# A change to a kernel

A Trainium2 kernel in raw Bass. Each change is traced through the code before it is run; then its result is given, and at the end why.

## The inputs

From the reference program:

~~~python
D_MODEL = 1024
BATCH = 1
SEQ = 256
DEPTH = 1
N_HEADS = 8
N_KV_HEADS = 2
HEAD_DIM = 64
WINDOW = 128
BLOCK = 128
ATTN_Q = N_HEADS * HEAD_DIM
ATTN_KV = N_KV_HEADS * HEAD_DIM
N_BUCKETS = 32
MAX_EXACT = N_BUCKETS // 2
MAX_DISTANCE = 128
GM_WIDTH = 512
GM_GROUPS = 4
GM_GROUP_DIM = GM_WIDTH // GM_GROUPS
GM_CHUNK = 128
IN_WIDTH = ATTN_Q + 2 * ATTN_KV + 2 * GM_WIDTH + 2 * D_MODEL
N_GROUPS = 4
EXPERTS_PER_GROUP = 8
N_EXPERTS = N_GROUPS * EXPERTS_PER_GROUP
TOP_K = 2
D_EXPERT = 512
MOE_BLOCK = 128
EPS = 1e-6
NEG = -1e30
DEPTH_2 = 2
CHUNK = 64
CONV_CH = 512
CONV_WIDTH = 3
GLA_HEADS = 4
GLA_DK = 64
GLA_DV = 128
GLA_KW = GLA_HEADS * GLA_DK
GLA_VW = GLA_HEADS * GLA_DV
GATE_RANK = 16
GATE_NORMALIZER = 16.0
GATE_LOG_MIN = -1.0
MIX_WIDTH = CONV_CH + GLA_VW
IN_WIDTH_2 = 3 * CONV_CH + 2 * GLA_KW + 2 * GLA_VW + GATE_RANK
D_FF = 2816
N_EXPERTS_2 = 8
D_FF_EXPERT = 2816
N_DENSE = (DEPTH_2 + 1) // 2
N_MOE = DEPTH_2 // 2
LN_EPS = 1e-5
RMS_EPS = 1e-6
def setup_inputs(seed=0):
    out = dict(first_inputs(seed))
    for name, value in second_inputs(seed + 1).items():
        if name != "x":
            out[name + "_2"] = value
    return out
def setup_inputs(seed=0):
    import zlib
    import numpy as np
    out = dict(_drawn_inputs(seed))
    spreads = {}
    factors = {'sinks': 4.456,
     'gm_ln_g': 3.038,
     'gm_ln_b': 2.764,
     'b_router_g': 8.0,
     'b_router_e': 3.885,
     'gk_b_2': 7.548,
     'gla_norm_w_2': 5.591}
    for name, (base, spread) in spreads.items():
        noise = np.random.default_rng([zlib.crc32(name.encode()), seed]).standard_normal(out[name].shape)
        drawn = base * np.exp(spread * noise) if base else spread * noise
        out[name] = jnp.asarray(drawn.astype(out[name].dtype))
    for name, factor in factors.items():
        out[name] = (out[name] * factor).astype(out[name].dtype)
    return out
~~~

## The kernel

This version passes the check below. Parts that the changes do not touch are left out, as marked.

~~~python
from contextlib import ExitStack
import math
import numpy as np
import concourse.bass as bass
from concourse import mybir
F32 = mybir.dt.float32
I32 = mybir.dt.int32
ALU = mybir.AluOpType
ACT = mybir.ActivationFunctionType
AX = mybir.AxisListType.X
P = 128
HALF = 64
D = 1024
KD = D // P
T = 256
TT = T // P
CH = 512
# ... lines 18 to 20 left out
HEADS, HD, GROUP_HEADS = 8, 64, 4
# ... lines 22 to 30 left out
NE2 = 8
# ... lines 32 to 34 left out
FH = F2 // 2
TH = FH // P
KQ = KD // 2
QUARTER = KQ * FH
BANK_TILES = 6
PER_HALF = 4 * KQ + TH
def used_by(n, k):
    first = isinstance(n, int) and n == 0
    return n * PER_HALF + (k + 1 - (0 if first else TH))
# ... lines 44 to 48 left out
SIDE2 = (6, 7, 6, 7, 6, 7, 6, 7, 6)
GATE_BANK, UP_BANK, Y_BANK = 0, 2, 4
# ... lines 51 to 64 left out
class Count:
    def __init__(self, sem):
        self.sem, self.n = sem, 0
# ... lines 68 to 91 left out
def build(nc, a, out):
    with ExitStack() as ctx:
        def sb(name, shape, dt=F32):
            return ctx.enter_context(nc.sbuf_tensor(name, shape, dt))
        def sem(name):
            return ctx.enter_context(nc.semaphore(name))
# ... lines 98 to 103 left out
        arena = sb("arena", [P, 13824])
        ident = sb("ident", [P, P])
# ... lines 106 to 119 left out
        w_router2 = sb("w_router2", [P, KD, NE2])
# ... lines 121 to 135 left out
        gate_col = sb("gate_col", [P, KD])
# ... lines 137 to 202 left out
        y_slot = view(6144, D)
        pick = view(7168, TT, SL)
        pickw = view(7424, TT, SL)
        pickT = view(7680, TT, P)
        yT = view(7936, KD, CAP2)
        gated2 = view(0, TH * CAP2)
        hid2 = view(1024, TH * CAP2)
        x_rows = view(2048, KQ, CAP2)
        gate_sum, up_sum, dense_hid = view(0, TH, T), view(5120, TH, T), view(8576, TH, T)
        ada_w = view(3072, 2, KD, CH)
        ada_part = view(11264, 2, CH)
        first_part = view(3072, PARTS, CH)
        ps = ctx.enter_context(nc.psum_tensor("ps", [P, 8, CH], F32))
        ring_full = [sem(f"ring_full{i}") for i in range(SLOTS)]
        ring_free = sem("ring_free")
        part_step, part_read = sem("part_step"), sem("part_read")
        gate_row = [sem(f"gate_row{k}") for k in range(KQ)]
        up_row = [sem(f"up_row{k}") for k in range(KQ)]
# ... lines 221 to 226 stand in the diff
        PH = [{n: sem(f"{n}_{ph}") for n in ("gate_full", "up_full", "silu_done", "hid_ready", "y_free", "y_full",
                                             "side_full", "side_free", "pick_ready")}
              for ph in ("moe1", "ffn", "moe2")]
        ada_step, ada_cols, cleared = (sem(s) for s in ("ada_step", "ada_cols", "cleared"))
        x_summed, x_done, x_gained = sem("x_summed"), sem("x_done"), sem("x_gained")
        x_stats, tile_ready = sem("x_stats"), sem("tile_ready")
        ada_full = [sem(f"ada_full{i}") for i in range(2)]
        got_x, got_vec, got_pos, got_spatial, got_router, got_rows = (
            sem(s) for s in ("got_x", "got_vec", "got_pos", "got_spatial", "got_router", "got_rows"))
        got_layer, got_gains = sem("got_layer"), sem("got_gains")
        stored = sem("stored")
        consts_step, first_consts, masks_ready, consts_ready = (
            sem(s) for s in ("consts_step", "first_consts", "masks_ready", "consts_ready"))
        got_rel, got_sinks = sem("got_rel"), sem("got_sinks")
        dist_ready, reached_ready = sem("dist_ready"), sem("reached_ready")
        act_step = sem("act_step")
        quads_ready = sem("quads_ready")
# ... lines 244 to 247 left out
        S = {s: Count(sem(s)) for s in names}
        H = {s: c.sem for s, c in S.items()}
        silu_c, exps_done, sink_exp, gk_e, gk_l, router_exp = (
            sem(s) for s in ("silu_c", "exps_done", "sink_exp", "gk_e", "gk_l", "router_exp"))
# ... lines 252 to 261 left out
        GATE_AT, UP_AT, DOWN_AT = 0, QUARTER, 2 * QUARTER
        held_gate = flat[:, GATE_AT:UP_AT].rearrange("p (k n) -> p k n", k=KQ)
        held_up = flat[:, UP_AT:DOWN_AT].rearrange("p (k n) -> p k n", k=KQ)
        held_down = flat[:, DOWN_AT:DOWN_AT + TH * D].rearrange("p (f n) -> p f n", f=TH)
        START = None
        def side_op(i, k):
            if i is START:
                return k
            if isinstance(i, int) and i == 0:
                return {0: 2, 1: 3, 8: 4}[k]
            return i * len(SIDE2) + (k - 4)
        def bank_spans(cap):
            return [(f * cap, min(BANK_TILES, TH - f) * cap) for f in range(0, TH, BANK_TILES)]
        dense_spans = [(f, min(f + 2, TH)) for f in range(0, TH, 2)]
# ... lines 276 to 285 left out
        def _(sp):
# ... lines 287 to 313 left out
            def small(dst, src, got):
                sp.dma_start(dst, src, allow_slow_non_contiguous=True).then_inc(got, 16)
# ... lines 316 to 375 left out
            def load_quarter(w, e, v, q, at, place, full, n):
                for j in range(KQ):
                    if n is None:
                        left_by_ring(at + (j + 1) * FH)
                    else:
                        use = j + (at // QUARTER) * KQ
                        sp.wait_ge(piece_used, used_by(n, use) if q else used_by(n - 1, 2 * KQ + use))
# ... lines 383 to 386 left out
            def load_downs(e, v, n):
                for f in range(TH):
                    if n is None:
                        left_by_ring(DOWN_AT + (f + 1) * D)
                    else:
                        sp.wait_ge(piece_used, used_by(n - 1, 4 * KQ + f))
                    sp.dma_start(held_down[:, f, :], expert_rows(wd, e, v * FH, FH)[:, f, :]).then_inc(down_row[f], 16)
            load_quarters(0, 0, 0, None)
            load_downs(0, 0, None)
            for place, full, w, first in ((held_gate, gate_row, wg, 0), (held_up, up_row, wu, KQ)):
                for j in range(KQ):
                    sp.wait_ge(piece_used, first + j + 1)
# ... lines 399 to 401 left out
            with sp.Fori(1, NE2) as e:
# ... lines 403 to 408 left out
            load_downs(NE2 - 1, 1, 2 * NE2)
# ... lines 410 to 414 left out
        def _(pool):
# ... lines 416 to 421 left out
            const(pool.memset(ident[:, :], 0.0))
            const(pool.affine_select(out=ident[:, :], in_=ident[:, :], compare_op=ALU.not_equal, fill=1.0, base=0,
# ... lines 424 to 468 left out
            def clear(layer):
# ... lines 470 to 472 left out
                if layer == 0:
                    pool.memset(y_slot, 0.0).then_inc(cleared, 1)
                    pool.memset(pickT, 0.0).then_inc(cleared, 1)
# ... lines 476 to 486 left out
        def _(act):
            def load(dst, src, s):
                act.dma_start(dst, src, allow_slow_non_contiguous=True).then_inc(s, 16)
# ... lines 490 to 599 left out
            def second_experts():
# ... lines 601 to 603 left out
                with act.If(flag == 1):
                    def silu(used):
                        act.wait_ge(piece_used, used)
# ... lines 607 to 609 left out
                    def next_rows(c, up_used):
                        for k in range(KQ):
                            act.wait_ge(piece_used, up_used + k)
                            act.activation(x_rows[:, k, :], xT[:, c * KQ + k, 0:CAP2], ACT.Copy).then_inc(rows_ready, 1)
                    def new_rows(i):
                        act.wait_ge(q["side_free"], side_op(i, 0) + 1)
                        act.activation(x_rows, xT[:, 0:KQ, 0:CAP2], ACT.Copy).then_inc(rows_ready, KQ)
                        act.wait_ge(q["side_free"], side_op(i, 1) + 1)
                    act.wait_ge(q["side_free"], side_op(START, 1) + 1)
# ... lines 619 to 637 left out
            def tokens(spans):
                for t in range(TT):
                    for half in range(2):
                        bank = group()
                        dst, src = h_tok[:, t, half * CH:(half + 1) * CH], ps[:, bank, :]
                        if spans:
                            q = CH // KD
                            dst = h_tok[:, t, :].rearrange("p (k q) -> p q k", k=KD)[:, half * q:(half + 1) * q, :]
                            src = src.rearrange("p (q k) -> p q k", k=KD)
                        act.activation(dst, src, ACT.Copy).then_inc(a_free, 1)
# ... lines 648 to 694 left out
        def _(dve):
            nv, nf = [0], [0]
            def step(ins, name="dve_step", wait=True):
                c = S[name]
                c.n += 1
                ins.then_inc(c.sem, 1)
                if wait:
                    dve.wait_ge(c.sem, c.n)
# ... lines 703 to 905 left out
            def stats(v, t, i):
                at = 84 + 12 * t + 6 * i
                return dve.bn_stats(stat[:, at:at + 6], v[:, t, i * 512:(i + 1) * 512])
# ... lines 909 to 923 left out
            for t in range(TT):
                ins = stats(gv, t, 0)
# ... lines 926 to 971 left out
            for g in range(6):
# ... lines 973 to 975 left out
                step(dve.tensor_tensor(pg, pg, stat[:, 32 + st:32 + st + nh].unsqueeze(2)
                                       .to_broadcast([P, nh, CH // nh]), ALU.mult), "probs_ready", wait=False)
# ... lines 978 to 1001 left out
            def normed_sum(t, half, bank, gate):
                cols = slice(half * CH, (half + 1) * CH)
# ... lines 1004 to 1006 left out
                step(stats(x, t, half), wait=half == 1)
# ... lines 1008 to 1013 left out
            def first_max(dst, src, val, n, scratch, g):
                step(dve.tensor_reduce(val, src, AX, ALU.max))
                step(dve.tensor_tensor(dst, src, val.unsqueeze(2).to_broadcast([P, g, n]), ALU.is_equal))
                step(dve.tensor_tensor(dst, dst, rev[:, NE1 - n:NE1].unsqueeze(1).to_broadcast([P, g, n]), ALU.mult))
                step(dve.tensor_reduce(scratch, dst, AX, ALU.max))
                step(dve.tensor_tensor(dst, dst, scratch.unsqueeze(2).to_broadcast([P, g, n]), ALU.is_equal))
# ... lines 1020 to 1024 left out
            freed_wait(dve.tensor_tensor(logits, ps[:, b, 0:72].rearrange("p (a b) -> p a b", a=2),
                                         b_router[:, :].unsqueeze(1).to_broadcast([P, 2, 36]), ALU.add))
# ... lines 1027 to 1029 left out
            step(dve.tensor_tensor(r2(80, 4), logits[:, :, 0:4], gmax.unsqueeze(2).to_broadcast([P, 2, 4]), ALU.subtract),
                 "router_logits")
            step(dve.tensor_scalar(r2(88, 4), r2(72, 4), 1.0, 1e30, ALU.subtract, ALU.mult))
            scores, first, second = r2(160, NE1), r2(224, NE1), r2(0, NE1)
            step(dve.tensor_tensor(scores.rearrange("p t (g e) -> p t g e", g=NG),
                                   logits[:, :, NG:NG + NE1].rearrange("p t (g e) -> p t g e", g=NG),
                                   r2(88, 4).unsqueeze(3).to_broadcast([P, 2, NG, EG]), ALU.add))
# ... lines 1037 to 1043 left out
            top2(scores, first, second, m1, m2, sc2, NE1)
            step(dve.tensor_tensor(rt[:, 310:312], m2, m1, ALU.subtract), "router_logits", wait=False)
            step(dve.tensor_tensor(chosen_by[:, :, 0:NE1], first, second, ALU.add), "chosen_ready", wait=False)
# ... lines 1047 to 1052 left out
            step(dve.tensor_tensor(first, first, w1.unsqueeze(2).to_broadcast([P, 2, NE1]), ALU.mult))
            step(dve.tensor_tensor(second, second, w2.unsqueeze(2).to_broadcast([P, 2, NE1]), ALU.mult))
            step(dve.tensor_tensor(combine[:, :, 0:NE1], first, second, ALU.add))
# ... lines 1056 to 1083 left out
            def dense_product(q, i, per, j, unit, h):
                dve.wait_ge(q["silu_done"], i * per + (j + 1))
                dve.wait_ge(q["up_full"], i * per + (j + 1))
                dve.tensor_tensor(hid[:, unit % 2, h * 2 * T:(h + 1) * 2 * T], silu_g[:, j % 2, :], ps[:, 5, :], ALU.mult)\
                   .then_inc(q["hid_ready"], 1)
            def dense_sum(q, downs, e, weight):
                dve.wait_ge(*downs)
                for t in range(TT):
                    for half in range(2):
                        dst = tok[:, t, half * CH:(half + 1) * CH]
                        ins = dve.scalar_tensor_tensor(out=dst, in0=ps[:, 2 * t + half, :], scalar=weight(t),
                                                       in1=dst, op0=ALU.mult, op1=ALU.add)
                ins.then_inc(q["y_free"], 1)
                dve.wait_ge(q["y_free"], e + 1)
            def weight_of(e):
                return lambda t: combine[:, t, bass.ds(e, 1)]
            def side(q, banks, i, k):
                dve.wait_ge(q["side_full"], i * len(banks) + (len(banks) + k + 1))
                return banks[k]
            def side_free(q, banks, ins, i, k):
                ins.then_inc(q["side_free"], 1)
                dve.wait_ge(q["side_free"], i * len(banks) + (len(banks) + k + 1))
# ... lines 1106 to 1115 left out
            def dispatched(q, banks, i, k, width):
                for c in range(2):
                    b = side(q, banks, i, k + c)
                    side_free(q, banks, dve.tensor_copy(xT[:, 4 * c:4 * c + 4, 0:width],
                                                        ps[:, b, 0:4 * width].rearrange("p (a b) -> p a b", a=4)), i, k + c)
            def combined(q, banks, i, k, last=False):
                for c in range(4):
                    t, half = c // 2, c % 2
                    b = side(q, banks, i, k + c)
                    dst = x[:, t, half * CH:(half + 1) * CH]
                    side_free(q, banks, dve.tensor_tensor(dst, dst, ps[:, b, :], ALU.add), i, k + c)
                    if last:
                        ins = stats(x, t, half)
                if last:
                    ins.then_inc(x_stats, 1)
            def picked(q, banks, i, k, width):
                b = side(q, banks, i, k)
                side_free(q, banks, dve.tensor_copy(pickT[0:width, :, :], ps[0:width, b, 0:TT * P]
                                                    .rearrange("p (a b) -> p a b", a=TT)), i, k)
            def slot_product(q, i, per, j, n):
                dve.wait_ge(q["silu_done"], i * per + (j + 1))
                dve.wait_ge(q["up_full"], i * per + (j + 1))
                dve.tensor_tensor(hid[:, j % 2, 0:n], silu_g[:, j % 2, 0:n], ps[:, 7, 0:n], ALU.mult)\
                   .then_inc(q["hid_ready"], 1)
            def first_slots(q, cap):
                width = EPG1 * cap
                build_picks(q, 0, EPG1, cap)
                dve.memset(stat[:, 126:127], 0.0).then_inc(q["side_free"], 5)
                dispatched(q, SIDE1, -1, 5, width)
                dve.memset(stat[:, 127:128], 0.0).then_inc(q["y_free"], 1)
                with dve.Fori(0, NE1 // 2) as i:
                    slot_product(q, i, 2, 0, F1 // P * cap)
                    combined(q, SIDE1, i, 0)
# ... lines 1149 to 1153 left out
                    for half in range(2):
                        cols = slice(half * CH, (half + 1) * CH)
                        ins = dve.tensor_tensor(y_slot[0:width, cols], ps[0:width, 4 + half, :], gB[0:width, 1, cols], ALU.mult)
                    ins.then_inc(q["y_free"], 1)
                combined(q, SIDE1, NE1 // 2, 0)
            def gated_tok(q, n, summed):
                dve.wait_ge(q["y_free"], n)
# ... lines 1161 to 1165 left out
            def first_all(q):
                per = 2 * F1 // FU
                for j in range(4):
                    dve.wait_ge(q["side_full"], j + 1)
                    dve.tensor_copy(hT[:, 2 * j:2 * j + 2, :], ps[:, j, :].rearrange("p (k n) -> p k n", k=2))\
                       .then_inc(q["side_free"], 1)
# ... lines 1172 to 1194 left out
            def second_weights():
# ... lines 1196 to 1200 left out
                step(dve.tensor_tensor(r2(160, 8), r2(160, 8), w1.unsqueeze(2).to_broadcast([P, 2, 8]), ALU.mult))
                step(dve.tensor_tensor(r2(176, 8), r2(176, 8), w2.unsqueeze(2).to_broadcast([P, 2, 8]), ALU.mult))
# ... lines 1203 to 1207 left out
            def second_slots(q, cap):
# ... lines 1209 to 1214 left out
                    ins.then_inc(q["pick_ready"], 1)
                def clear(bank, done):
                    for b, (_, n) in enumerate(bank_spans(cap)):
                        ins = dve.memset(ps[:, bank + b, 0:n], 0.0)
                    ins.then_inc(done, 1)
                def gates_taken(n):
                    dve.wait_ge(q["silu_done"], n + 1)
                    clear(GATE_BANK, gate_clear)
                def product(used):
                    dve.wait_ge(piece_used, used)
                    for b, (at, n) in enumerate(bank_spans(cap)):
                        dve.tensor_tensor(hid2[:, at:at + n], gated2[:, at:at + n], ps[:, UP_BANK + b, 0:n], ALU.mult)\
                           .then_inc(q["hid_ready"], 1)
# ... lines 1228 to 1239 stand in the diff
                    dve.memset(ps[:, Y_BANK:Y_BANK + 2, 0:4 * cap], 0.0).then_inc(y_clear, 1)
# ... lines 1241 to 1268 stand in the diff
                    taken(dve.tensor_copy(pickT[0:cap, :, :], ps[0:cap, SIDE2[8], 0:TT * P]
                                          .rearrange("p (a b) -> p a b", a=TT)), n)
                clear(GATE_BANK, gate_clear)
                clear(UP_BANK, q["up_full"])
                dve.wait_ge(q["side_full"], 1)
                dve.tensor_copy(x_rows, ps[:, SIDE2[0], 0:KQ * cap].rearrange("p (a b) -> p a b", a=KQ))\
                   .then_inc(rows_ready, KQ)
                moved(START)
                clear_y()
                second_weights()
                build_pickw(0)
                gained_x()
                second_pick(1, cap)
# ... lines 1282 to 1284 left out
                gates_taken(1)
                moved(0)
                product(used_by(1, PER_HALF - 1))
                up_taken(1)
                weighted(0)
                build_pickw(1)
                with dve.Fori(1, NE2) as i:
                    second_pick(i + 1, cap)
                    gates_taken(i * 2)
                    product(used_by(i * 2, PER_HALF - 1))
                    up_taken(i * 2)
                    y_taken(i - 1)
                    clear_y()
                    gates_taken(i * 2 + 1)
# ... lines 1299 to 1314 stand in the diff
                    for j, (lo, hi) in enumerate(dense_spans):
                        k = (2 * kk + which) * len(dense_spans) + j
                        dve.wait_ge(sum_full, n * (4 * len(dense_spans)) + (k + 1))
                        src = ps[:, 4 + which, 0:(hi - lo) * T].rearrange("p (a b) -> p a b", b=T)
                        if kk == 0:
                            ins = dve.tensor_copy(rows[:, lo:hi, :], src)
                        else:
                            ins = dve.tensor_tensor(rows[:, lo:hi, :], rows[:, lo:hi, :], src, ALU.add)
                        ins.then_inc(sum_free, 1)
                        dve.wait_ge(sum_free, n * (4 * len(dense_spans)) + (k + 1))
                def half_in(n):
                    for kk in range(2):
                        summed(gate_sum, n, kk, 0)
                        summed(up_sum, n, kk, 1)
                    dve.wait_ge(q["silu_done"], n + 1)
                def half_product(n):
                    dve.tensor_tensor(dense_hid, gate_sum, up_sum, ALU.mult).then_inc(q["hid_ready"], 1)
                    dve.wait_ge(q["hid_ready"], n + 1)
# ... lines 1333 to 1335 left out
                dve.wait_ge(piece_used, used_by(1, PER_HALF - 1))
                half_product(1)
                with dve.Fori(1, NE2) as i:
                    half_in(i * 2)
                    dense_sum(q, (piece_used, used_by(i * 2, PER_HALF - 1)), i - 1, weight_of(i - 1))
                    half_product(i * 2)
                    half_in(i * 2 + 1)
                    dve.wait_ge(piece_used, used_by(i * 2 + 1, PER_HALF - 1))
                    half_product(i * 2 + 1)
                dense_sum(q, (piece_used, used_by(2 * NE2, PER_HALF - 1 - 4 * KQ)), NE2 - 1, weight_of(NE2 - 1))
                gated_tok(q, NE2, x_done)
                for t in range(TT):
                    for half in range(2):
                        ins = stats(x, t, half)
                ins.then_inc(x_stats, 1)
# ... lines 1351 to 1356 left out
            def last_norm():
                dve.wait_ge(x_stats, 1)
# ... lines 1359 to 1387 left out
            for layer in range(2):
# ... lines 1389 to 1404 left out
                for dst in (q2T, k2T, k_tok):
                    b = group()
                    freed_wait(dve.tensor_copy(dst, bank2(b)))
                b = group()
                dve.wait_ge(got_layer, 64 * (layer + 1))
                freed_wait(dve.tensor_tensor(gk, bank2(b), gkbB[:, :].unsqueeze(1).to_broadcast([P, 2, T]), ALU.add))
# ... lines 1411 to 1428 left out
                for par in range(2):
                    b = group()
                    freed_wait(dve.tensor_tensor(scT[:, par, :, :], bank4(b),
                                                 chunk_triu[:, :].unsqueeze(1).to_broadcast([P, 4, P]), ALU.mult))
# ... lines 1433 to 1475 left out
                step(dve.tensor_tensor(sg8, sg8, glnB[:, :].unsqueeze(1).to_broadcast([P, TT * GH, DV]), ALU.mult))
                step(dve.tensor_tensor(o_tok, o_tok, sg_tok, ALU.mult))
                for t in range(TT):
                    step(dve.tensor_tensor(o8[:, GH * t:GH * t + GH, :], o8[:, GH * t:GH * t + GH, :],
                                           stat[:, 8 + GH * t:8 + GH * t + GH].unsqueeze(2).to_broadcast([P, GH, DV]),
# ... lines 1481 to 1505 left out
                if layer == 0:
# ... lines 1507 to 1514 left out
                    for t in range(TT):
                        for half in range(2):
                            dve.wait_ge(PH[1]["y_full"], 2 * t + half + 1)
                            normed_sum(t, half, 2 * t + half, 1)
                            if t == half == 0:
                                dve.wait_ge(ada_cols, ADA_CHUNKS)
                                step(dve.tensor_tensor(modT[:, 2, :], ps[:, 6, 0:48], colB[:, 48:96], ALU.add))
                                dve.memset(stat[:, 122:123], 0.0).then_inc(PH[1]["y_free"], 1)
                                modulation(colC[:, 3, :], colC[:, 4, :], SC1, SH1, 2)
                        normed_tile(t)
                else:
                    assert rows_got + 32 == ROWS_LN2
                    rows_got += 32
                    step(dve.tensor_scalar(gate_col[:, :], sec(G2, 2), 1.0, None, ALU.add))
                    b = group()
                    freed_wait(dve.tensor_copy(r2(0, 8), ps[:, b, 0:16].rearrange("p (a b) -> p a b", a=2)))
                    top2(r2(0, 8), r2(160, 8), r2(176, 8), m1, m2, sc2, NE2)
                    step(dve.tensor_tensor(rt[:, 16:18], m2, m1, ALU.subtract), wait=False)
                    step(dve.memset(rt[:, 18:32], 0.0), "router_logits", wait=False)
                    step(dve.tensor_tensor(chosen_by[:, :, 0:NE2], r2(160, 8), r2(176, 8), ALU.add), "chosen_ready",
                         wait=False)
                    slots(1, NE2, CAP2, EPG2)
# ... lines 1537 to 1542 left out
        def _(pe):
# ... lines 1544 to 1547 left out
            def mm(*args, **kw):
                ins = pe.matmul(*args, **kw)
                if owed[0]:
                    ins.then_inc(owed_to[0], owed[0])
                    owed[0] = 0
                    return None
                return ins
            def tr(*args):
                ins = pe.transpose(*args)
                if owed[0]:
                    ins.then_inc(owed_to[0], owed[0])
                    owed[0] = 0
                    return None
                return ins
# ... lines 1562 to 1574 left out
            def keep_busy(n, scalar_bank=False):
# ... lines 1576 to 1581 left out
                for _ in range(n):
                    mm(ps[:, bank, :].rearrange("p (a b) -> p a b", a=4), ident[:, :],
                       ident[:, :].unsqueeze(1).to_broadcast([P, 4, P]), start=True, stop=True)
# ... lines 1585 to 1591 left out
            def transposes(src, n, rows_, bank, rid=P):
                for j in range(n):
                    last = tr(ps[0:P, bank, j * rows_:(j + 1) * rows_], src(j), ident[0:rid, 0:rid])
# ... lines 1595 to 1597 left out
            pe.transpose(ps[:, gv_(), 0:104], vecA, ident[0:104, 0:104]).then_inc(v_full, 1)
            pe.transpose(ps[:, gv_(), 0:96], vecB, ident[0:96, 0:96]).then_inc(v_full, 1)
# ... lines 1600 to 1603 left out
            def ada_product(m, c):
                s = take()
                bank = ga_()
                for half in range(2):
                    for g in range(4):
                        k = 4 * half + g
                        last = mm(ps[32 * g:32 * g + 32, bank, :], csT[:, m, k:k + 1].to_broadcast([P, 32]),
# ... lines 1611 to 1614 left out
            def sums_turn(i, bank, at):
                pe.wait_ge(part_step, KD * (i + 1))
                for f in range(4):
                    for h in range(2):
                        lo = f * P + h * HALF
                        last = mm(ps[h * HALF:(h + 1) * HALF, bank, at + f:at + f + 1],
                                  first_part[:, i % PARTS, lo:lo + HALF], ones[:, 0:1], start=True, stop=True)
                free(1, part_read)
                return last
            def ada_turn(m, c, bank, at):
                pe.wait_ge(a_free, row_group[m, c])
                for f in range(4):
                    for h in range(2):
                        lo = f * P + h * HALF
# ... lines 1629 to 1734 left out
            pe.transpose(ps[:, gv_(), 0:7 * KD], vecC, ident[0:7 * KD, 0:7 * KD]).then_inc(v_full, 1)
# ... lines 1736 to 1752 left out
            for part in range(2):
                turned = gv_()
                for i in range(4):
                    last = sums_turn(4 * part + i, turned, 4 * i)
# ... lines 1757 to 1796 left out
            for blk in range(2):
                pe.wait_ge(H["pT_ready"], 2 + 4 * blk)
                bank = gv_()
                for hd in range(HEADS):
                    base, kv = HD * (hd % 2), hd // GROUP_HEADS
                    dst = ps[base:base + HD, bank, (hd // 2) * P:(hd // 2 + 1) * P]
                    if blk == 0:
                        last = mm(dst, v_tok[:, 0, kv * HD:(kv + 1) * HD],
                                         pT[:, hd // 4, (hd % 4) * P:(hd % 4 + 1) * P], start=True, stop=True)
                    else:
                        for kt in range(2):
                            at = (2 * (hd % 2) + kt) * P
                            last = mm(dst, v_tok[:, kt, kv * HD:(kv + 1) * HD],
# ... lines 1810 to 1836 left out
            def router(w, n):
                bank = gv_()
                for t in range(TT):
                    for k in range(KD):
                        for half in range(2):
                            c0 = t * P + half * HALF
                            last = mm(ps[half * HALF:(half + 1) * HALF, bank, t * n:(t + 1) * n], hT[:, k, c0:c0 + HALF],
# ... lines 1844 to 1846 left out
            def dense_in(q, gate, up, n, i, per, j):
                for h in range(n // FU):
# ... lines 1849 to 1851 left out
                    if j + h:
                        pe.wait_ge(q["hid_ready"], i * per + (j + h))
                    feature_major(up, h_rhs, (2 * h, 2 * h + 1), 5).then_inc(q["up_full"], 1)
            def dense_down(q, w, n, i, per, j, unit, opens, closes):
                for h in range(n // FU):
                    pe.wait_ge(q["hid_ready"], i * per + (j + h + 1))
# ... lines 1858 to 1864 left out
            def ada_columns(c):
                pe.wait_ge(ada_step, KD * (c + 1))
                for f in range(4):
                    for h in range(2):
                        lo = f * P + h * HALF
                        last = mm(ps[h * HALF:(h + 1) * HALF, 6, 4 * c + f:4 * c + f + 1],
                                  ada_part[:, c % 2, lo:lo + HALF], ones[:, 0:1], start=True, stop=True)
# ... lines 1872 to 1876 left out
            def first_all(q, at):
                per = 2 * F1 // FU
                for j in range(4):
                    for kt in (2 * j, 2 * j + 1):
                        for t in range(TT):
                            c = (kt % 2) * T + t * P
                            last = tr(ps[:, j, c:c + P], h_tok[:, t, kt * P:(kt + 1) * P], ident[:, :])
                    last.then_inc(q["side_full"], 1)
                pe.wait_ge(q["side_free"], 4)
                with pe.Fori(0, NE1 // 2) as i:
# ... lines 1887 to 1894 left out
                    pe.wait_ge(q["y_free"], i * 2 + 1)
                    dense_down(q, w, F1, i, per, 2, 1, True, True).then_inc(ring_free, 1)
                pe.wait_ge(q["y_free"], NE1)
            def second_all(q):
                def part_in(n, kk):
                    for which, (w, full) in enumerate(((held_gate, gate_row), (held_up, up_row))):
# ... lines 1901 to 1911 left out
                        free(KQ, piece_used)
# ... lines 1913 to 1915 left out
                def half_down(n, opens):
                    pe.wait_ge(q["hid_ready"], n)
                    for f in range(TH):
                        pe.wait_ge(down_row[f], n * 16)
                        for t in range(TT):
                            for half in range(2):
                                last = mm(ps[:, 2 * t + half, :], dense_hid[:, f, t * P:(t + 1) * P],
                                          held_down[:, f, half * CH:(half + 1) * CH],
                                          start=(opens and f == 0), stop=(not opens and f == TH - 1))
                        last.then_inc(piece_used, 1)
                half_in(0)
                half_in(1)
                half_down(1, True)
                with pe.Fori(1, NE2) as i:
                    half_in(i * 2)
                    half_down(i * 2, False)
                    half_in(i * 2 + 1)
                    pe.wait_ge(q["y_free"], i)
                    half_down(i * 2 + 1, True)
                half_down(2 * NE2, False)
                pe.wait_ge(q["y_free"], NE2)
            def side(q, banks, i, k):
                n, same = len(banks), [j for j in range(k) if banks[j] == banks[k]]
                used = same[-1] + n if same else max(j for j in range(k, n) if banks[j] == banks[k])
                pe.wait_ge(q["side_free"], i * n + (used + 1))
                return banks[k]
            def dispatch(q, banks, i, k, picks, width):
                pe.wait_ge(q["pick_ready"], picks)
                for c in range(2):
# ... lines 1945 to 1950 left out
                    last.then_inc(q["side_full"], 1)
            def first_dispatch(q, banks, k, width):
                pe.wait_ge(q["pick_ready"], 1)
                for c in range(2):
# ... lines 1955 to 1959 left out
                    last.then_inc(q["side_full"], 1 if c else k + 1)
            def combine_(q, banks, i, k, width):
                for c in range(4):
                    t, half = c // 2, c % 2
                    mm(ps[:, side(q, banks, i, k + c), :], pickT[0:width, t, :], y_slot[0:width, half * CH:(half + 1) * CH],
                       start=True, stop=True).then_inc(q["side_full"], 1)
            def weights_turned(q, banks, i, k, width):
                bank = side(q, banks, i, k)
                for t in range(TT):
                    last = tr(ps[0:width, bank, t * P:(t + 1) * P], pickw[:, t, 0:width], ident[:, :])
                last.then_inc(q["side_full"], 1)
            def by_halves(s, n, bank, cap, at):
                for f in range(n // P):
                    for k in range(KD):
                        for c in range(2):
                            last = mm(ps[c * HALF:(c + 1) * HALF, bank, f * cap:(f + 1) * cap],
                                      slot(s, KD, n)[:, k, f * P + c * HALF:f * P + (c + 1) * HALF],
# ... lines 1977 to 1983 left out
            def up_in(q, s, n, i, per, j, cap, at):
                if j:
                    pe.wait_ge(q["hid_ready"], i * per + j)
                by_halves(s, n, 7, cap, at).then_inc(q["up_full"], 1)
            def first_slots(q, at, cap):
                width, kf = EPG1 * cap, F1 // P
                first_dispatch(q, SIDE1, 5, width)
                with pe.Fori(0, NE1 // 2) as i:
                    pe.wait_ge(q["side_free"], i * 7 + 7)
                    gate_in(q, full_at(at, i, 0), F1, i, 2, 0, cap, 0)
                    up_in(q, full_at(at, i, 1), F1, i, 2, 0, cap, 0)
                    pe.wait_ge(q["y_free"], i + 1)
# ... lines 1996 to 2003 left out
                    pe.wait_ge(q["hid_ready"], i * 2 + 2)
# ... lines 2005 to 2011 left out
                pe.wait_ge(q["y_free"], NE1 // 2 + 1)
                combine_(q, SIDE1, NE1 // 2, 0, width)
                pe.wait_ge(q["side_free"], 7 * (NE1 // 2 + 1) + 4)
            def second_slots(q, cap):
                def quarter(w, full, n, kk, bank):
                    for k in range(KQ):
                        pe.wait_ge(rows_ready, n * (2 * KQ) + (kk * KQ + (k + 1)))
                        pe.wait_ge(full[k], n * 32 + (kk * 16 + 16))
                        for f in range(TH):
                            at = f % BANK_TILES * cap
                            for c in range(2):
                                last = mm(ps[c * HALF:(c + 1) * HALF, bank + f // BANK_TILES, at:at + cap],
                                          w[:, k, f * P + c * HALF:f * P + (c + 1) * HALF], x_rows[:, k, :],
                                          start=False, stop=(k == KQ - 1), skip_group_check=True)
                        last.then_inc(piece_used, 1)
# ... lines 2027 to 2030 left out
                        quarter(held_gate, gate_row, n, kk, GATE_BANK)
                        pe.wait_ge(q["up_full"], n + 1)
                        quarter(held_up, up_row, n, kk, UP_BANK)
                def half_down(n, y_cleared):
                    pe.wait_ge(y_clear, y_cleared)
                    for f in range(TH):
                        pe.wait_ge(down_row[f], n * 16)
                        if f % BANK_TILES == 0:
                            pe.wait_ge(q["hid_ready"], n * 2 + (f // BANK_TILES - 1))
                        for dt in range(KD):
                            for c in range(2):
                                last = mm(ps[c * HALF:(c + 1) * HALF, Y_BANK + dt // 4, (dt % 4) * cap:(dt % 4 + 1) * cap],
                                          held_down[:, f, dt * P + c * HALF:dt * P + (c + 1) * HALF],
# ... lines 2044 to 2056 stand in the diff
                        if i is not START:
                            pe.wait_ge(q["side_free"], side_op(i, 0))
                        for kt in range(4):
                            for t in range(TT):
                                for c in range(2):
                                    lo = (4 * b + kt) * P + c * HALF
                                    last = mm(ps[c * HALF:(c + 1) * HALF, SIDE2[b], kt * cap:(kt + 1) * cap],
                                              h_tok[:, t, lo:lo + HALF], pick[:, t, 0:cap],
                                              start=(t == 0), stop=(t == TT - 1))
                        last.then_inc(q["side_full"], 1)
                def combined(i, first):
                    for c in range(4):
                        pe.wait_ge(q["side_free"], side_op(i, first + c) - 1)
                        t, half = c // 2, c % 2
                        mm(ps[:, SIDE2[first + c], :], pickT[0:cap, t, :], y_slot[0:cap, half * CH:(half + 1) * CH],
                           start=True, stop=True).then_inc(q["side_full"], 1)
                def weights(i):
                    pe.wait_ge(q["side_free"], side_op(i, 8) - 1)
                    pe.wait_ge(q["pick_ready"], i * 2 + 2)
                    for t in range(TT):
                        last = tr(ps[0:cap, SIDE2[8], t * P:(t + 1) * P], pickw[:, t, 0:cap], ident[:, :])
                    last.then_inc(q["side_full"], 1)
                dispatch_to(START, 1)
                half_in(0)
                half_in(1)
                half_down(1, 1)
                dispatch_to(0, 3)
                weights(0)
                with pe.Fori(1, NE2) as i:
                    with pe.Fori(0, 2) as v:
                        half_in(i * 2 + v)
                        half_down(i * 2 + v, i + v)
                    dispatch_to(i, i * 2 + 3)
# ... lines 2090 to 2098 stand in the diff
                pe.wait_ge(v_free, nv[0])
                pe.wait_ge(a_free, na[0])
            def first_experts():
                assert r.seq == MOE1_SEQ
                at = r.loop(NE1 // 2, 6)
                settled()
                flag = pe.value_load(fits[0:1, 0:1], min_val=0, max_val=1)
                with pe.If(flag == 1):
                    first_slots(PH[0], at, CAP1)
                with pe.Else():
                    first_all(PH[0], at)
            def second_experts():
                assert r.seq == MOE2_SEQ
                settled()
# ... lines 2113 to 2118 left out
            def find_slots(layer, ne):
                for t in range(TT):
                    for half in range(2):
                        bank = ga_()
                        for j in range(4):
                            last = tr(ps[:, bank, j * P:(j + 1) * P], hT[:, 4 * half + j, t * P:(t + 1) * P], ident[:, :])
# ... lines 2125 to 2138 left out
            for layer in range(2):
# ... lines 2140 to 2211 left out
                for par in range(2):
                    base, bank = DK * par, gv_()
                    for t in range(TT):
                        for f in range(2):
                            at = (2 * t + f) * P
                            hd = 2 * f + par
                            last = mm(ps[:, bank, at:at + DV], scT[:, par, 2 * t + f, :],
                                      v2[:, t, hd * DV:(hd + 1) * DV], start=True, stop=False,
                                      skip_group_check=True)
                            for c in (2 * t, 2 * t + 1):
# ... lines 2222 to 2224 left out
                                last = mm(ps[ob:ob + CK, bank, at:at + DV],
                                          q2T[base:base + DK, f, c * CK:(c + 1) * CK],
                                          state[base:base + DK, c - 1, f, :], start=False, stop=True,
                                          skip_group_check=True)
# ... lines 2229 to 2237 left out
                for t in range(TT):
                    for half, s in enumerate(cuts):
                        for k in range(4):
                            mm(ps[:, banks[t][half], :], cbT[:, k, t * P:(t + 1) * P], slot(s, KD, CH)[:, k, :],
                               start=(k == 0), stop=False, skip_group_check=True)
# ... lines 2243 to 2245 left out
                for t in range(TT):
                    pe.wait_ge(H["ya_ready"], 2 + 2 * layer + t)
                    for half, s in enumerate(cuts):
                        for k in range(4):
                            last = mm(ps[:, banks[t][half], :], ygT[:, k, t * P:(t + 1) * P], slot(s, KD, CH)[:, 4 + k, :],
                                      start=False, stop=(k == 3), skip_group_check=True)
# ... lines 2252 to 2255 left out
                if layer == 0:
# ... lines 2257 to 2275 left out
                    pe.wait_ge(PH[1]["hid_ready"], S2)
# ... lines 2277 to 2288 left out
                    pe.wait_ge(PH[1]["y_free"], 1)
                else:
                    router(w_router2, NE2)
                    find_slots(1, NE2)
# ... lines 2293 to 2314 left out
~~~

## The check

Each version is built for the chip and then run in the instruction-level simulator with its race detector on. The run must end, and the outputs must be finite and agree with the reference within bounds. A version can fail by a data race, a semaphore race, a deadlock, NaN or inf, wrong values, a read of memory that it has not written, or a refusal by the build. The simulator fills memory that was never written with NaN and refuses most reads of bytes that still belong to an earlier tile.

## Change 1, to the kernel above

~~~diff
--- before.py
+++ after.py
@@ -221,6 +221,7 @@
         down_row = [sem(f"down_row{f}") for f in range(TH)]
         piece_used = sem("piece_used")
         gate_clear, y_clear = sem("gate_clear"), sem("y_clear")
+        last_y = sem("last_y")
         rows_ready = sem("rows_ready")
         sum_full, sum_free = sem("sum_full"), sem("sum_free")
         v_full, v_free, a_full, a_free = sem("v_full"), sem("v_free"), sem("a_full"), sem("a_free")
@@ -1228,12 +1229,14 @@
                 def up_taken(n):
                     dve.wait_ge(q["hid_ready"], n * 2 + 2)
                     clear(UP_BANK, q["up_full"])
+                def y_half(half):
+                    ks = slice(4 * half, 4 * half + 4)
+                    return dve.tensor_tensor(yT[:, ks, :], ps[:, Y_BANK + half, 0:4 * cap]
+                                             .rearrange("p (a b) -> p a b", a=4),
+                                             gate_col[:, ks].unsqueeze(2).to_broadcast([P, 4, cap]), ALU.mult)
                 def y_taken(i):
                     for half in range(2):
-                        ks = slice(4 * half, 4 * half + 4)
-                        ins = dve.tensor_tensor(yT[:, ks, :], ps[:, Y_BANK + half, 0:4 * cap]
-                                                .rearrange("p (a b) -> p a b", a=4),
-                                                gate_col[:, ks].unsqueeze(2).to_broadcast([P, 4, cap]), ALU.mult)
+                        ins = y_half(half)
                     ins.then_inc(q["y_free"], 1)
                     dve.wait_ge(q["y_free"], i + 1)
                 def clear_y():
@@ -1241,28 +1244,24 @@
                 def taken(ins, n):
                     ins.then_inc(q["side_free"], 1)
                     dve.wait_ge(q["side_free"], n)
+                def slotted_half(i, k, half):
+                    n = side_op(i, k) + 1
+                    dve.wait_ge(q["side_full"], n)
+                    taken(dve.tensor_copy(y_slot[0:cap, half * CH:(half + 1) * CH], ps[0:cap, SIDE2[k], :]), n)
                 def slotted(i, first):
                     for half in range(2):
-                        n = side_op(i, first + half) + 1
-                        dve.wait_ge(q["side_full"], n)
-                        taken(dve.tensor_copy(y_slot[0:cap, half * CH:(half + 1) * CH],
-                                              ps[0:cap, SIDE2[first + half], :]), n)
+                        slotted_half(i, first + half, half)
                 def moved(i, cs=(0, 1)):
                     for c in cs:
                         n = side_op(i, c) + 1
                         dve.wait_ge(q["side_full"], n)
                         taken(dve.tensor_copy(xT[:, 4 * c:4 * c + 4, 0:cap], ps[:, SIDE2[c], 0:4 * cap]
                                               .rearrange("p (a b) -> p a b", a=4)), n)
-                def added(i, c, first, last=False):
-                    n = side_op(i, first + c) + 1
-                    t, half = c // 2, c % 2
+                def added(i, t, half, k):
+                    n = side_op(i, k) + 1
                     dve.wait_ge(q["side_full"], n)
                     dst = x[:, t, half * CH:(half + 1) * CH]
-                    taken(dve.tensor_tensor(dst, dst, ps[:, SIDE2[first + c], :], ALU.add), n)
-                    if last:
-                        ins = stats(x, t, half)
-                        if c == 3:
-                            ins.then_inc(x_stats, 1)
+                    taken(dve.tensor_tensor(dst, dst, ps[:, SIDE2[k], :], ALU.add), n)
                 def weighted(i):
                     n = side_op(i, 8) + 1
                     dve.wait_ge(q["side_full"], n)
@@ -1299,16 +1298,19 @@
                     moved(i)
                     slotted(i, 2)
                     for c in range(4):
-                        added(i, c, 4)
-                    weighted(i)
+                        added(i, c // 2, c % 2, 4 + c)
                     product(used_by(i * 2 + 1, PER_HALF - 1))
                     up_taken(i * 2 + 1)
+                    weighted(i)
                     build_pickw(i + 1)
-                dve.wait_ge(piece_used, used_by(2 * NE2, PER_HALF - 1 - 4 * KQ))
-                y_taken(NE2 - 1)
-                slotted(NE2, 0)
-                for c in range(4):
-                    added(NE2, c, 2, True)
+                for half in range(2):
+                    dve.wait_ge(last_y, half + 1)
+                    y_half(half).then_inc(q["y_free"], 1)
+                    slotted_half(NE2, 3 * half, half)
+                    for t in range(TT):
+                        added(NE2, t, half, 3 * half + 1 + t)
+                        ins = stats(x, t, half)
+                ins.then_inc(x_stats, 1)
             def second_all(q):
                 gained_x()
                 def summed(rows, n, kk, which):
@@ -2044,13 +2046,45 @@
                                           hid2[:, f * cap:(f + 1) * cap], start=False, stop=(f == TH - 1),
                                           skip_group_check=True)
                         last.then_inc(piece_used, 1)
+                def turned_half(i, k, half):
+                    pe.wait_ge(q["side_free"], side_op(i, k) - (1 if k else 0))
+                    for j in range(4):
+                        last = tr(ps[0:cap, SIDE2[k], j * P:(j + 1) * P], yT[:, 4 * half + j, :], ident[:, :])
+                    last.then_inc(q["side_full"], 1)
                 def turned(i, first):
                     pe.wait_ge(q["y_free"], i)
                     for half in range(2):
-                        pe.wait_ge(q["side_free"], side_op(i, first + half) - (1 if first + half else 0))
-                        for j in range(4):
-                            last = tr(ps[0:cap, SIDE2[first + half], j * P:(j + 1) * P], yT[:, 4 * half + j, :], ident[:, :])
-                        last.then_inc(q["side_full"], 1)
+                        turned_half(i, first + half, half)
+                def last_sums(k, half):
+                    for t in range(TT):
+                        pe.wait_ge(q["side_free"], side_op(NE2, k + t) - 1)
+                        mm(ps[:, SIDE2[k + t], :], pickT[0:cap, t, :], y_slot[0:cap, half * CH:(half + 1) * CH],
+                           start=True, stop=True).then_inc(q["side_full"], 1)
+                def last_down():
+                    n = 2 * NE2
+                    pe.wait_ge(y_clear, NE2)
+                    for half in range(2):
+                        for f in range(TH):
+                            if half == 0:
+                                pe.wait_ge(down_row[f], n * 16)
+                                if f % BANK_TILES == 0:
+                                    pe.wait_ge(q["hid_ready"], n * 2 + (f // BANK_TILES - 1))
+                            for dt in range(4 * half, 4 * half + 4):
+                                for c in range(2):
+                                    last = mm(ps[c * HALF:(c + 1) * HALF, Y_BANK + half, (dt % 4) * cap:(dt % 4 + 1) * cap],
+                                              held_down[:, f, dt * P + c * HALF:dt * P + (c + 1) * HALF],
+                                              hid2[:, f * cap:(f + 1) * cap], start=False, stop=(f == TH - 1),
+                                              skip_group_check=True)
+                            if f == TH - 1:
+                                last.then_inc(last_y, 1)
+                            if half == 1 and f == 2:
+                                pe.wait_ge(q["y_free"], NE2)
+                                turned_half(NE2, 0, 0)
+                            if half == 1 and f == 6:
+                                last_sums(1, 0)
+                    pe.wait_ge(q["y_free"], NE2 + 1)
+                    turned_half(NE2, 3, 1)
+                    last_sums(4, 1)
                 def dispatch_to(i, picks):
                     pe.wait_ge(q["pick_ready"], picks)
                     for b in range(2):
@@ -2090,9 +2124,7 @@
                     turned(i, 2)
                     combined(i, 4)
                     weights(i)
-                half_down(2 * NE2, NE2)
-                turned(NE2, 0)
-                combined(NE2, 2)
+                last_down()
                 pe.wait_ge(q["side_free"], side_op(NE2, 5) + 1)
             def settled():
                 assert not owed[0]
~~~

### Trace

1. Hunks in order.
 - Semaphore `last_y` is new.
 - DVE `y_taken` is split into `y_half(half)`: it reads PSUM bank 4 or 5 and writes half of `yT`.
 - `slotted_half(i, k, half)` copies bank `SIDE2[k]` to half of `y_slot`. `added(i, t, half, k)` loses its stats branch.
 - In the DVE loop `weighted(i)` moves behind `product` and `up_taken`.
 - The DVE tail becomes two rounds: `last_y`, `y_half`, `slotted_half(NE2, 3*half, half)`, two `added`, stats.
 - PE gains `turned_half`, `last_sums(k, half)` and `last_down`. The last down projection runs bank 4 first, then bank 5, with transposes and sums mixed in.
 - The PE tail calls `last_down()` in place of `half_down`, `turned`, `combined`.

2. Numbers. `SIDE2` alternates 6, 7 and has 9 entries, so `side_op(i, k) = 9i + k - 4` for i >= 1. For i=1, k=0 gives 5 and k=8 gives 13. For i=7, k=8 gives 67. For i=8, k=0..5 gives 68..73. Operation number m raises `side_full` and `side_free` to m+1. A wait `side_free >= m` therefore means operations 0..m-1 are drained.

3. Moved `weighted(i)`: can it deadlock? On PE, trip i runs both `half_in`/`half_down` pairs, then `dispatch_to(i)`, `turned(i, 2)`, `combined(i, 4)`, `weights(i)`. DVE's `product(used_by(2i+1, 26))` needs `half_down(2i+1)`, which precedes `dispatch_to(i)` on PE, and `moved(i)` already waited for that dispatch. For i=1 the count is 3*27+16 = 97, and PE reaches 4*16+3*11 = 97. `up_taken` waits only on `hid_ready` from the product itself. No cycle arises here.

4. Does the move disturb `pickT` or `pickw`? `weighted(i)` writes `pickT` after `added` for k=7 has seen `side_full`, so `combined(i)` has finished reading. `build_pickw(i + 1)` still follows `weighted(i)`, whose `side_full` wait covers the transposes reading `pickw`. The next dispatch into bank 6 waits `side_op(i+1, 0)` = `side_op(i, 8) + 1`. Trips 1, 4 and 7 give the same relation: 14, 41, 68.

5. Removed `piece_used` increments: `last_down` raises none, where the old call took it from 421 to 432. The old DVE tail waited `used_by(16, 10)` = 16*27+0 = 432, and that line is gone from this branch. `load_downs(NE2-1, 1, 16)` waits `used_by(15, 16+f)` = 405+6+f, at most 421, which `half_down(15)` supplies. The SP's last lines are left out, so nothing is concluded from them.

6. Entry waits of `last_down`. `y_clear >= 8`: one `clear_y` before the loop and seven inside give 8. `down_row[f] >= 256` is the old half_down(16) value. `hid_ready >= 31` at f=0 and 32 at f=6; sixteen halves of two spans give 32. The half=1 pass reads the same `held_down` and `hid2` later on the same queue. No wait is short here.

7. Could DVE collide with PE in the Y banks? `last_y` goes to 1 on the last matmul into bank 4, and `y_half(0)` reads bank 4 while PE writes bank 5. The Trainium skill's PSUM page keys collisions by bank and quadrant, and matmuls complete in program order, so `dve.wait_ge(last_y, half + 1)` orders both reads.

8. `y_free`: the loop leaves 7. `y_half(0)` makes 8, matching `pe.wait_ge(q["y_free"], NE2)`; `y_half(1)` makes 9, matching `NE2 + 1`. So `yT` is ordered before each `turned_half`. Its earlier readers, `turned(7, 2)`, were covered by `slotted(7, 2)`.

9. `turned_half(NE2, 0, 0)` at f=2 waits `side_free >= 68`, reached by `weighted(7)`. It writes bank 6 and raises `side_full` to 69. DVE's `slotted_half(NE2, 0, 0)` waits for 69, copies bank 6 to `y_slot[0:cap, 0:512]`, and only then raises `side_free` to 69.

10. `last_sums(1, 0)` at f=6: what orders its read of that `y_slot` half? With t=0, k=1 the wait is `pe.wait_ge(q["side_free"], side_op(NE2, k + t) - 1)` = 69-1 = 68. That value was already there before step 9's copy; it was the wait for the transpose itself. PE then runs `mm(ps[:, 7, :], pickT[0:cap, 0, :], y_slot[0:cap, 0:512])`. The copy's completion is signalled by 69, which this matmul does not await.

11. Does another line supply the edge? Between the transpose and the sum, PE has only the f=3..6 matmuls for half 1, which carry no waits (`down_row` and `hid_ready` waits are under `half == 0`). `y_free >= 8` comes from `y_half(0)`, which precedes the copy on DVE. Those matmuls give time, but engines synchronise only through semaphores, as the Trainium skill's architecture overview states. The DVE write and the PE read are unordered.

12. Why the old tail was sound with the same `- 1`: `combined(NE2, 2)` had c=0 at k=2, waiting 70-1 = 69, exactly the copy of half 0 at k=0. For c=1 at k=3 it waited 70, the copy of half 1 at k=1. The lag of two positions matched. In the new order the copy is directly before the sum, so the lag reaches one operation too early.

13. The other sums. t=1, k=2 waits 69, so that read is ordered. For half 1: `turned_half(NE2, 3, 1)` waits 71-1 = 70, bank 7 last drained by k=1, fine. `slotted_half(NE2, 3, 1)` raises 72. `last_sums(4, 1)`, t=0 waits `side_op(8, 4) - 1` = 71, again short of 72, and reads `y_slot[.., 512:1024]` right after the transposes, with no matmuls between. There PE would very likely read old contents. t=1, k=5 waits 72.

14. Termination and build: DVE does `added` at k=1, 2, 4, 5, so `side_free` ends at 74, equal to `side_op(NE2, 5) + 1`. All operands are shapes already used by the same engines, and `x_stats` rises once, on the last stats. No hang or refusal appears in the printed lines.

15. Weighing: two missing edges on `y_slot`, both present on every schedule. The first met is `last_sums(1, 0)` at t=0, PE reading while DVE's copy is unordered with it; the second could also make values wrong. The race detector should report the missing order first, so the forecast is a data race on `y_slot`.

Verdict before the run: it fails with a data race (chance of passing: 4 in 100).

### Result

The version failed with a data race.

~~~text
RaceCondition: Single-core race (core 0)
READ(arena) without proper synchronization with prior op WRITE(arena) which is DVE instruction #1382, but this READ is only synchronized with DVE instructions through #1381.
Prior Instruction I-3479 : DVE TensorCopy wait:S[side_full_moe2]>=69 out=[dt.float32@arena_set+6144:[[13824, 80], [1, 512]]] in=[dt.float32@ps_set+3072:[[4096, 80], [1, 512]]]  update:S[side_free_moe2]++1
Current Instruction I-8769 :  PE Matmult wait:S[side_free_moe2]>=68 out=[dt.float32@ps_set+3584:[[4096, 128], [1, 512]]] in=[dt.float32@arena_set+6144:[[13824, 80], [1, 512]], dt.float32@arena_set+7680:[[13824, 80], [1, 128]]] start_tensor_calc=True stop_tensor_calc=True tile_size=(128, 128) tile_position=(0, 0)  update:S[side_full_moe2]++1
~~~

## Trying a fix

Steps 10 and 13 found it: I-8769 is `last_sums(1, 0)` at t=0, waiting 68 while reading `y_slot` at `arena_set+6144`; I-3479, DVE #1382, is the copy that raises 69. A repair must await the copy in both halves: `side_op(NE2, k)`, 69 and 72.

~~~diff
--- before.py
+++ after.py
@@ -2058,5 +2058,5 @@
                 def last_sums(k, half):
                     for t in range(TT):
-                        pe.wait_ge(q["side_free"], side_op(NE2, k + t) - 1)
+                        pe.wait_ge(q["side_free"], side_op(NE2, k))
                         mm(ps[:, SIDE2[k + t], :], pickT[0:cap, t, :], y_slot[0:cap, half * CH:(half + 1) * CH],
                            start=True, stop=True).then_inc(q["side_full"], 1)
~~~

Each half's sums now wait for 69 or 72, the increments of the copies at k=0 and k=3. The t=1 waits keep their old values, which also cover the drains of banks 6 and 7. Both copies follow transposes already issued on PE, so no cycle appears, and `side_free` still ends at 74. The remaining risk is a fault behind this one, such as a left-out user of the missing `piece_used` increments; the printed tail counts agree. Chance of passing: 91 in 100.

The patched version passed the check.

The run confirms that waits of 69 and 72 order both sums behind their copies, and that the counts still end; it was not run on a chip. The patch cures the fault. The t=1 sums keep the counts they had, so no surplus order is added, and only the unsafe overlap of copy and first sum is given up. The forecast's worry over `piece_used` was a guess at left-out lines. The printed lines show no other place to mend.

## Why change 1 failed

The rule comes from the Trainium skill's architecture overview: engines run in parallel and synchronise only through semaphores, so the consumer on PE has to await a count that cannot be reached before the DVE copy is complete; here the first such count of `side_free` is the one that the copy itself raises. Before change 1, both copies of `slotted(NE2, 0)` came ahead of the sums, two positions before their first readers, so a wait of "index minus one" reached them.

On a chip. PE may read stale data there (not run).

The trace in hindsight. Steps 10 and 11 decided it, and steps 12 and 13 recount correctly.

Step 4 is false in one place: "The next dispatch into bank 6 ... Trips 1, 4 and 7". The PE loop ends at 7, so after trip 7 no dispatch follows; the wait of 68 belongs to `turned_half(NE2, 0, 0)`.

Step 6's "sixteen halves of two spans give 32" rests partly on left-out lines, which likely hold the product for half 0. Step 13's "very likely read old contents" is a guess, not run. The message reported the first half alone; the missing edge of half 1 rests on the count, and the patched version closes it with the same line.

To carry over. When a change alters how many counted operations lie between a producer and its consumer, recompute each wait whose count is an index less a fixed lag. The count must not be reachable before the producer is complete, and a lag that suited the old order can fall short in the new one.
